# A change to a kernel

A Trainium2 kernel in raw Bass. Each change is traced through the code before it is run; then its result is given, and at the end why.

## The inputs

From the reference program:

~~~python
D_MODEL = 1024
BATCH = 1
SEQ = 256
DEPTH = 4
N_MIXERS = 3
N_A = (DEPTH + 2) // 3
N_B = (DEPTH + 1) // 3
N_C = DEPTH // 3
ATTN_GROUPS = ((128, 1), (512, 4), (2048, 16))
N_GROUPS = len(ATTN_GROUPS)
HEADS_PER_GROUP = 16
HEAD_DIM = 64
ROT_DIM = HEAD_DIM // 4
ROPE_THETA = 500000.0
QKV_WIDTH = 3 * N_GROUPS * HEADS_PER_GROUP * HEAD_DIM
ATTN_OUT_WIDTH = HEADS_PER_GROUP * HEAD_DIM
SC_WIDTH = 3
CONF_CONV_WIDTH = 31
FFN_DIM = 2816
FFN_CONV_WIDTH = 3
EPS_RMS = 1e-6
EPS_LN = 1e-5
NEG_INF = -1e30
DEPTH_2 = 1
N_META = 16
A_HEADS = 4
A_DK = 64
A_DV = 2 * A_DK
B_HEADS = 4
B_DQ = 128
B_DC = 256
B_DV = 128
IDX_HEADS = 8
IDX_DIM = 64
IDX_TOPK_MAX = 256
REL_BUCKETS = 32
REL_MAX_DIST = 128
N_BIAS_HEADS = A_HEADS + B_HEADS
D_FF = 2816
Q_BLOCK = 128
EPS = 1e-6
A_SCALE = A_DK ** -0.5
B_SCALE = B_DC ** -0.5
N_IN = sum(IN_SIZES)
IN_SPLITS = [int(v) for v in np.cumsum(IN_SIZES)[:-1]]
D_MIX = A_HEADS * A_DV + B_HEADS * B_DV
_drawn_inputs = setup_inputs
def setup_inputs(seed=0):
    out = dict(first_inputs(seed))
    for name, value in second_inputs(seed + 1).items():
        if name != "x":
            out[name + "_2"] = value
    return out
def setup_inputs(seed=0):
    import zlib
    import numpy as np
    out = dict(_drawn_inputs(seed))
    spreads = {}
    factors = {'cc_b_pw1': 7.819,
     'cc_b_dw': 3.794,
     'cc_ln_b': 7.971,
     'cc_b_pw2': 4.695,
     'rel_bias_2': 5.611,
     'ffn1_norm_2': 8.0,
     'mix_norm_2': 7.46,
     'a_q_norm_2': 8.0,
     'a_k_norm_2': 8.0,
     'a_lambda_q2_2': 26.448,
     'a_lambda_k2_2': 22.84,
     'a_subln_2': 200.0,
     'b_kv_norm_2': 8.0,
     'b_q_norm_2': 8.0,
     'ffn2_norm_2': 23.109,
     'a_lambda_q1_2': 8.0,
     'a_lambda_k1_2': 8.0}
    for name, (base, spread) in spreads.items():
        noise = np.random.default_rng([zlib.crc32(name.encode()), seed]).standard_normal(out[name].shape)
        drawn = base * np.exp(spread * noise) if base else spread * noise
        out[name] = __import__('jax').numpy.asarray(drawn.astype(out[name].dtype))
    for name, factor in factors.items():
        out[name] = (out[name] * factor).astype(out[name].dtype)
    return out
~~~

## The kernel

This version passes the check below. Parts that the changes do not touch are left out, as marked.

~~~python
import math
from contextlib import ExitStack
import numpy as np
import concourse.bass as bass
from concourse import mybir
F32 = mybir.dt.float32
F32R = mybir.dt.float32r
BF16 = mybir.dt.bfloat16
I32 = mybir.dt.int32
ALU = mybir.AluOpType
ACT = mybir.ActivationFunctionType
AX = mybir.AxisListType.X
# ... lines 13 to 15 left out
TW = SEQ + META
D = 1024
# ... lines 18 to 26 left out
SW = 256
# ... lines 28 to 31 left out
BUCKETS = 32
# ... lines 33 to 46 left out
def constants():
# ... lines 48 to 55 left out
    half = BUCKETS // 2
    for i in range(SKEW - 1):
# ... lines 58 to 60 left out
        elif n < half:
            b = n
        else:
            large = np.float32(np.log(np.float32(n) / np.float32(half))) / np.float32(math.log(128 / half))
            b = min(half + int(np.float32(large * np.float32(half))), BUCKETS - 1)
# ... lines 66 to 77 left out
TABLES = {"ffn_in": ACT.Silu, "swiglu": ACT.Silu, "cc_in": ACT.Sigmoid, "qk": ACT.Exp}
FIRST_BY_K = ("qk", "sc_ch", "cc_in", "ffn_in", "swiglu", "z")
class Phase:
    def __init__(self, kind, n, kts, src, c0=META, w=SEQ, gain=0, bias=None, scale=1.0, layer=0, no=0):
        self.kind, self.n, self.kts, self.src = kind, n, kts, src
# ... lines 83 to 85 left out
        self.s0, self.off, self.base, self.before, self.prev, self.nxt = 0, 0, {}, None, None, None
        self.ko = kind in FIRST_BY_K
    def slab(self, j):
        return self.s0 + j - self.off
    def slot(self, j):
        return self.slab(j) % 2
# ... lines 92 to 110 left out
def build(nc, A, out):
# ... lines 112 to 136 left out
    for l in range(DEPTH):
        kind = l % 3
        gain = dict(gain=A["mix_norm_post"][l:l + 1, :])
        phases.append(Phase("prenorm", 0, [], None, gain=col["mix_norm_pre"] + l * KD, c0=META, w=SEQ))
# ... lines 141 to 160 left out
        phases.append(Phase("prenorm", 0, [], None, gain=col["ffn_norm_pre"] + l * KD, c0=META, w=SEQ))
        phases.append(Phase("ffn_in", 11, K8, cols(A["ffn_w_in"][l], (0, FF), (SW, SW)), layer=l))
        phases.append(Phase("out", 1, O22, wide(A["ffn_w_out"][l], O22), gain=A["ffn_norm_post"][l:l + 1, :]))
        phases.append(Phase("postnorm", 0, [], None))
    def swiglu(tag, c0, w):
        phases.append(Phase("prenorm", 0, [], None, gain=col[tag + "_norm_2"], c0=c0, w=w))
        g, u = kmajor(A[tag + "_w_gate_2"][0]), kmajor(A[tag + "_w_up_2"][0])
        phases.append(Phase("swiglu", 11, K8, lambda i, j: (g, u)[j][:, :, bass.ds(i * SW, SW)], c0=c0, w=w))
        phases.append(Phase("add", 2, K22, ffn_out(A[tag + "_w_down_2"][0]), c0=c0, w=w, scale=0.5))
    swiglu("ffn1", 0, TW)
    phases.append(Phase("prenorm", 0, [], None, gain=col["mix_norm_2"], c0=0, w=TW))
# ... lines 172 to 178 left out
    swiglu("ffn2", META, SEQ)
    s = 0
    count = dict(t=0, da=2, db=2, mid=0, pre=0, post=0, tok=0, chn=0, hid=0, hh=0, fm=2, fs=2, tap=0, sc=0)
    previous = None
    streams = []
    for ph in phases:
        ph.s0 = s
        ph.off = int(ph.ko and previous is None and count["post"] > 0)
        ph.base = dict(count)
        ph.before = previous
        s += ph.n * ph.spb - ph.off
# ... lines 190 to 198 left out
        if ph.kind == "prenorm":
            count["pre"] += 1
            count["tok" if previous is None else "chn"] += 1
        if ph.kind == "postnorm":
            count["post"] += 1
        ph.follows = None
        if ph.kind in ("add", "postnorm"):
# ... lines 206 to 210 left out
        if ph.kind in ("ffn_in", "swiglu"):
            count["hid"] += KF
            count["hh"] += KF
        if ph.kind == "ffn_in":
# ... lines 215 to 217 left out
        if ph.kind in ("attention", "sc_b", "cc_mid"):
            count["hid"] += KD
        if ph.kind in ("sc_b", "cc_mid"):
            count["hh"] += KD
        if ph.kind in ("ffn_in", "cc_in", "swiglu", "sc_b"):
            count["sc"] += 4 * ph.n
    norm = None
    for ph, after in zip(phases, phases[1:]):
        ph.follows, after.prior, ph.next = after.kind, ph, after
    for ph in phases:
        norm = ph if ph.kind == "prenorm" else norm
        ph.norm = norm
        if ph.kind == "prenorm":
            ph.dense = ph.next
        if ph.kind == "postnorm":
            ph.dense = ph.next.next
    for prev, ph in zip(streams, streams[1:]):
        prev.nxt, ph.prev = ph, prev
    final = Phase("end", 0, [], None)
    final.base, final.before = count, previous
    n_par_loads = par_loads()
    with ExitStack() as ctx:
        def sb(name, shape, dt=F32):
            return ctx.enter_context(nc.sbuf_tensor(name, shape, dt))
        def sem(name):
            return ctx.enter_context(nc.semaphore(name))
        raw = [sb(f"raw{j}", [P, KD, SW]) for j in range(2)]
        w_hi = [sb(f"w_hi{j}", [P, KD, SW], F32R) for j in range(2)]
        w_lo = [sb(f"w_lo{j}", [P, KD, SW], F32R) for j in range(2)]
# ... lines 247 to 250 left out
        base = nc.sbuf_base
# ... lines 252 to 260 left out
        R_Q = region(48 * SEQ * 4)
# ... lines 262 to 267 left out
        w2_by = {kind: [put(f"w2_{part}_{kind}", [P, KD, SW], at + KD * SW * 4 * part, F32R) for part in range(2)]
                 for kind, at in (("ffn_in", R_M), ("sc_ch", R_M), ("cc_in", R_M), ("qk", R_Q + 8704), ("swiglu", R_Q + 8704))}
# ... lines 270 to 283 left out
        spread = put("spread", [P, 3, P], R_Q + 30 * D + D // 4)
# ... lines 285 to 313 left out
        ident = sb("ident", [P, P])
# ... lines 315 to 332 left out
        lexp = small[:, 18:20]
        sub08 = small[:, 20:21]
        rcol, rcol8 = small[:, 44:47], small[:, 48:51]
        gq8, eps_q = small[:, 52:53], small[:, 53:54]
        hstat = sb("hstat", [P, 30])
        hms = hstat[:, 28:30]
        osum, obias, ostd, orstd = cols1[:, 0:4], cols1[:, 4:6], cols1[:, 6:8], cols1[:, 8:10]
        hsum, hbias, hstd, rtok = cols1[:, 10:15], cols1[:, 15:17], cols1[:, 17:20], cols1[:, 20:23]
        relb = small[0:BUCKETS + 1, 32:40]
        iwq = sb("iwq", [P, 16])
        mark = sb("mark", [P, 27])
        warm = sb("warm", [P, 64])
        mstat = sb("mstat", [P, 56])
        top8 = sb("top8", [P, 16])
        ps = ctx.enter_context(nc.psum_tensor("ps", [P, 8, 512], F32))
# ... lines 348 to 354 stand in the diff
        par_landed, par_landed_pool = sem("par_landed"), sem("par_landed_pool")
        pos_landed, lam_landed, rel_landed = sem("pos_landed"), sem("lam_landed"), sem("rel_landed")
        consts_cast, par_turned, par_ready = sem("consts_cast"), sem("par_turned"), sem("par_ready")
        start_set, chain, lam_exp, cc_silu = sem("start_set"), sem("chain"), sem("lam_exp"), sem("cc_silu")
        relw_ready, rel_done, skew_ready, skew_stored, bias_landed = (
            sem("relw_ready"), sem("rel_done"), sem("skew_ready"), [sem(f"skew_stored{j}") for j in range(2)],
            sem("bias_landed"))
        trig_ready, lprod_ready, lam_done, lam_ready = (
            sem("trig_ready"), sem("lprod_ready"), sem("lam_done"), sem("lam_ready"))
        arg_ready = sem("arg_ready")
        sq_ready, sum_done, std_ready, rpre_ready, ahi_ready, a_ready = (
            sem("sq_ready"), sem("sum_done"), sem("std_ready"), sem("rpre_ready"), sem("ahi_ready"), sem("a_ready"))
        h_ready, osq_ready, obias_ready, hT_ready = sem("h_ready"), sem("osq_ready"), sem("obias_ready"), sem("hT_ready")
        scaled, rcol_done, rcol_ready, square_ready = (
            sem("scaled"), sem("rcol_done"), sem("rcol_ready"), sem("square_ready"))
        post_std, post_rstd, out_gained, turned = sem("post_std"), sem("post_rstd"), sem("out_gained"), sem("turned")
        hsq_ready, hst_ready, hag_ready, hms_ready, hstd_ready, rtok_ready = (
            sem("hsq_ready"), sem("hst_ready"), sem("hag_ready"), sem("hms_ready"), sem("hstd_ready"), sem("rtok_ready"))
        spread_ready, row_done, row_ready = sem("spread_ready"), sem("row_done"), sem("row_ready")
# ... lines 374 to 406 left out
        def bodies(eng, n, body, ko=False):
            lo = 1 if ko else 0
            if ko:
                body(0, False)
            if n > lo + 1:
                with eng.Fori(lo, n - 1) as i:
                    body(i, False)
            body(n - 1, True)
        def slot_free(eng, ph, i, j):
# ... lines 416 to 418 left out
            if ph.off and isinstance(i, int) and (i, j) in ((0, 1), (1, 0)):
# ... lines 420 to 438 left out
        def first_slab_from(ph):
            return {"attention": 1, "cc_mid": 1, "sc_b": 3, "ffn_in": 6}[ph.prior.kind]
# ... lines 441 to 458 left out
        def slab_view(t, ph, j, slot):
            if ph.kind in ("out", "v"):
                return wide_view(t[slot], ph.kts[j])
            if ph.kind == "ckv" and j == 1:
                return t[slot][:, :, 0:72]
            return t[slot][:, 0:ph.kts[j], :]
# ... lines 465 to 492 left out
        def gn_squares(act, n):
            for k, src in enumerate(norms[n][0]):
                slot = tiles_before[n] + k
                if slot >= KD:
                    owner = max(m for m in range(len(norms)) if tiles_before[m] <= slot - KD)
                    act.wait_ge(gn_sum, owner + 1)
                act.activation(work[:, slot % KD, 0:src.shape[-1]], src, ACT.Square).then_inc(gn_sq, 1)
# ... lines 500 to 548 left out
        def load_table(act, func):
            loaded[0] += 1
            act.activation(warm[:, loaded[0]:loaded[0] + 1], ident[:, 0:1], func)
# ... lines 552 to 615 left out
        def mix2_vector(dve, B, link):
# ... lines 617 to 646 left out
            def weigh(n):
# ... lines 648 to 650 left out
                if n < 8:
# ... lines 652 to 655 left out
                    dve.tensor_scalar(diag2[b][0], ident[:], s2_rinv[b][:, 0:1], None, ALU.mult)
                    dve.wait_ge(s2_part, n + 1)
                    dve.tensor_scalar(diag2[b][1], ident[:], s2_lam[b], -1.0, ALU.mult, ALU.mult).then_inc(s2_prob, 1)
# ... lines 659 to 667 left out
            def low_a(u):
# ... lines 669 to 671 left out
                dve.scalar_tensor_tensor(out=hid_lo[:, head, cols_q], in0=ps[:, 1 + 2 * (u % 2), 0:P], scalar=sub08,
                                         in1=hid_hi[:, head, cols_q].bitcast(F32), op0=ALU.mult, op1=ALU.subtract
                                         ).then_inc(oa_lo, 1)
            def low_b(n):
# ... lines 676 to 678 left out
                dve.tensor_tensor(hid_lo[:, 4 + head, cols_q], ps[:, 7, 0:P], hid_hi[:, 4 + head, cols_q].bitcast(F32),
                                  ALU.subtract).then_inc(ob_lo, 1)
# ... lines 681 to 730 left out
        def mix2_tensor(pe, B):
# ... lines 732 to 749 left out
            for k, (k0, kn) in enumerate(KT):
                for c in range(2):
                    mm = pe.transpose(ps[0:kn, (4, 5, 7)[k], c * P:(c + 1) * P], z[:, 16 + c, k0:k0 + kn], ident[:])
# ... lines 753 to 755 left out
            def scores(n):
# ... lines 757 to 760 left out
                if n < 8:
                    for m in range(2):
                        pe.matmul(ps[:, 2 * b + m, 0:w], ident[:], rel2[:, head, TW - w:TW], start=True, stop=False,
# ... lines 764 to 774 left out
            def turn(n):
# ... lines 776 to 778 left out
                for k, (k0, kn) in enumerate(KT[:2 + q]):
# ... lines 780 to 783 left out
                    else:
                        mm = pe.transpose(o, expd[b][0][:, k0:k0 + kn], ident[:])
# ... lines 786 to 814 left out
            def turn_a(u):
# ... lines 816 to 818 left out
                pe.transpose(ps[:, 1 + 2 * (u % 2), 0:P], o_tok[:, u, :], ident[:]).then_inc(oa_turned, 1)
# ... lines 820 to 835 left out
        def load_params(eng, share, landed):
            row, n = 0, 0
            for name, rows in param_rows():
                src = A[name]
                pieces = []
                if name in ("a_q_norm_2", "a_k_norm_2"):
                    for half in range(2):
                        pieces.append((p_stage[row % P:row % P + 1, row // P, half * HD:(half + 1) * HD], src))
# ... lines 844 to 859 left out
        def _(sp):
            xv = A["x"][0].rearrange("(t p) d -> p t d", p=P)
            sp.dma_start(ident[:], A["const"][:, C_IDENT:C_IDENT + P]).then_inc(ident_landed, 16)
            for t in range(2):
                sp.dma_start(h_tok[:, t, :], xv[:, t, :]).then_inc(x_landed, 16)
            cst = A["const"]
            sp.dma_start(blk64[:], cst[:, C_BLK:C_BLK + P]).then_inc(const_landed, 16)
            sp.dma_start(freq, cst[:, C_FREQ:C_FREQ + 2]).then_inc(const_landed, 16)
            sp.dma_start(mask_f[:], cst[:, C_MASK:C_MASK + 1024]).then_inc(const_landed, 16)
            sp.dma_start(pos_i[:], A["positions"].to_broadcast([P, SEQ])).then_inc(pos_landed, 16)
            for k, name in enumerate(("a_lambda_q1_2", "a_lambda_q2_2", "a_lambda_k1_2", "a_lambda_k2_2")):
                sp.dma_start(lvec[:, k:k + 1], A[name].rearrange("a d -> d a")).then_inc(lam_landed, 16)
            load_params(sp, 0, par_landed)
            sp.wait_ge(start_set, 1)
            sp.dma_start(relb[0:BUCKETS, :], A["rel_bias_2"]).then_inc(rel_landed, 16)
            for ph in phases:
                if not ph.n:
                    continue
                if ph.kind == "ckv":
                    sp.wait_ge(skew_stored[0], 16)
                    sp.wait_ge(skew_stored[1], 16)
                    sp.wait_ge(tile_done, ph.prior.base["t"])
                    skew = bass.AP(scratch.tensor, P - 1, [[N_BIAS * SKEW - 1, P], [SKEW, N_BIAS], [1, TW]])
                    sp.dma_start(rel2, skew).then_inc(bias_landed, 16)
                    sp.dma_start(tmp2[:, 0, :], A["const"][:, C_CAUSAL:C_CAUSAL + TW]).then_inc(bias_landed, 16)
                    sp.dma_start(uk[:], A["b_w_uk_2"][0].rearrange("h d c -> d h c")).then_inc(u_landed, 16)
                    sp.dma_start(uv[:], A["b_w_uv_2"][0].rearrange("h (c p) d -> p (h c) d", p=P)).then_inc(u_landed, 16)
                if ph.prev is rel_phase:
                    sp.wait_ge(hid_ready, rel_phase.base["hid"])
                    sp.dma_start(hot[:, 0:SKEW - 1], A["const"][0:BUCKETS + 1, C_HOT:C_HOT + SKEW - 1]
                                 ).then_inc(hot_landed, 16)
                def load(i, j, first=False):
                    src = ph.src(i, j)
                    if not first:
                        sp.wait_ge(lo_ready, i * ph.spb + (ph.slab(j) - 1))
                    sp.dma_start(slab_view(raw, ph, j, ph.slot(j)), src).then_inc(raw_landed[ph.slot(j)], 16)
                if ph.kind in ("z", "cc_in"):
                    for i in range(ph.n):
                        for j in range(ph.spb):
                            if i or j >= ph.off:
                                load(i, j)
                    continue
                if ph.kind == "out":
                    if ph.bias is not None:
                        sp.wait_ge(h_ready, 4 * ph.base["post"])
                        sp.dma_start(b_row[:], ph.bias.to_broadcast([P, D])).then_inc(bias_row_landed, 16)
                    for j in range(ph.spb):
                        load(0, j)
                        if j == first_slab_from(ph):
                            sp.wait_ge(tile_done, ph.base["t"])
                            sp.dma_start(raw2[:], ph.nxt.src(0, 0)).then_inc(raw2_landed, 16)
                    sp.wait_ge(hid_ready, ph.base["hid"])
                    if ph.base["post"]:
                        sp.wait_ge(h_ready, 4 * ph.base["post"])
                    sp.dma_start(g_row[:], ph.gain.to_broadcast([P, D])).then_inc(gain_landed, 16)
                    if ph.next.next.w == TW:
                        sp.dma_start(m_stage[:], A["meta_tokens_2"]).then_inc(meta_landed, 16)
                    continue
                lo = 0
                if ph.off:
                    load(0, 1)
                    lo = 1
                if ph.s0 == 0:
                    for j in range(2):
                        load(0, j, first=True)
                    lo = 1
                if ph.n > lo + 1:
                    with sp.Fori(lo, ph.n) as i:
                        for j in range(ph.spb):
                            load(i, j)
                elif ph.n > lo:
                    for j in range(ph.spb):
                        load(lo, j)
            sp.wait_ge(out_copied, 4)
            sp.dma_start(out[0].rearrange("(t p) d -> p t d", p=P), y_out[:]).then_inc(out_stored, 16)
            sp.wait_ge(out_stored, 16)
        @block.scalar
        def _(act):
            load_params(act, 1, par_landed)
            act.wait_ge(ident_landed, 16)
            act.wait_ge(const_landed, 48)
            act.copy(identb[:], ident[:]).then_inc(consts_cast, 1)
# ... lines 942 to 951 left out
            def split_hi(ph, i, j):
                act.wait_ge(raw_landed[ph.slot(j)], (i * (ph.spb // 2) + (ph.slab(j) // 2 + 1)) * 16)
                slot_free(act, ph, i, j)
                o, src = slab_view(w_hi, ph, j, ph.slot(j)), slab_view(raw, ph, j, ph.slot(j))
# ... lines 956 to 958 left out
                act.copy(o, src).then_inc(hi_ready, 1)
            def first_slab_hi(out):
                act.wait_ge(raw2_landed, 16 * (out.base["post"] + 1))
                act.wait_ge(hid_ready, out.base["hid"])
                act.copy(w2_by[out.nxt.kind][0][:], raw2[:]).then_inc(hi2_ready, 1)
            def split_ahead(ph, i, is_last):
                if not is_last:
                    split_hi(ph, i + 1, 0)
                elif ph.nxt is not None:
                    split_hi(ph.nxt, 0, ph.nxt.off)
# ... lines 969 to 977 left out
            for ph in phases:
                B = ph.base
                if ph.kind == "prenorm" and ph.before is None:
                    n, w = B["pre"], ph.w
                    if n:
                        rel_copies(act, ph.prior)
                    if n:
                        act.wait_ge(lo2_ready, B["post"])
                    for k in range(KD):
                        act.wait_ge(turned, KD * B["tok"] + k + 1)
# ... lines 988 to 994 left out
                    if ph.dense.off:
                        split_hi(ph.dense, 1, 0)
                    act.wait_ge(hms_ready, 2 * B["tok"] + 2)
# ... lines 998 to 1007 left out
                    if not ph.dense.off:
                        split_hi(ph.dense, 1, 0)
                    act.wait_ge(row_done, B["tok"] + 1)
                    act.copy(rpre[:, 0:w], ps[:, 7, 0:w]).then_inc(row_ready, 1)
                elif ph.kind == "prenorm":
                    n, c0, w = B["pre"], ph.c0, ph.w
# ... lines 1014 to 1018 left out
                    split_hi(ph.dense, 0, 1)
                    split_hi(ph.dense, 1, 0)
# ... lines 1021 to 1067 left out
                elif ph.kind == "out":
                    q0 = 4 * B["post"]
# ... lines 1070 to 1077 left out
                    def root(t, done):
                        act.wait_ge(osq_ready, q0 + done)
                        act.wait_ge(obias_ready, 2 * B["post"] + t + 1)
# ... lines 1081 to 1105 left out
                elif ph.kind == "ffn_in":
# ... lines 1107 to 1128 left out
                elif ph.kind in ("swiglu", "cc_in"):
                    w = ph.w
                    def body(i, is_last):
                        split_second(ph, i)
                        for j in range(2):
# ... lines 1134 to 1136 left out
                            if ph.kind == "swiglu":
# ... lines 1138 to 1237 left out
        def _(dve):
# ... lines 1239 to 1255 left out
            dve.tensor_copy(fold[0:HD], ident[0:HD, 0:HD])
            dve.tensor_copy(fold[HD:P], ident[HD:P, HD:P]).then_inc(fold_ready, 1)
# ... lines 1258 to 1262 left out
            link(dve.tensor_scalar(trig[0][:], trig[0][:], ROUND, None, ALU.subtract))
# ... lines 1264 to 1276 left out
            dve.tensor_scalar(trs[:, 0, :], trs[:, 1, :], 0.125, None, ALU.mult)
            dve.tensor_copy(halves(trc[:, 1, :]), by_parity(trig[5][:]))
            dve.tensor_scalar(halves(trc[:, 0, :]), by_parity(trig[5][:]), 0.125, None, ALU.mult).then_inc(tables_ready, 1)
            dve.wait_ge(par_ready, 2)
            dve.tensor_scalar(gq8, par[:, col["a_q_norm_2"]:col["a_q_norm_2"] + 1], 0.125, None, ALU.mult)
            dve.tensor_scalar(sub08, par[:, col["a_subln_2"]:col["a_subln_2"] + 1], (1.0 - LAM_INIT) * OA_SCALE, None, ALU.mult)
            dve.wait_ge(lam_exp, 1)
            dve.scalar_tensor_tensor(out=lam, in0=lexp[:, 0:1], scalar=LAM_INIT, in1=lexp[:, 1:2], op0=ALU.add,
                                     op1=ALU.subtract).then_inc(lam_ready, 1)
            dve.wait_ge(lam_ready, 1)
            def split_lo(ph, i, j):
                o, src, hi = (slab_view(t, ph, j, ph.slot(j)) for t in (w_lo, raw, w_hi))
                if ph.kind == "out" and j == 1:
                    dve.wait_ge(hi_half, ph.base["post"] + 1)
                    dve.tensor_tensor(o[:, 0:2, :], src[:, 0:2, :], hi[:, 0:2, :].bitcast(F32), ALU.subtract
                                      ).then_inc(lo_half, 1)
# ... lines 1293 to 1302 stand in the diff
                dve.tensor_tensor(lo[:], raw2[:], hi[:].bitcast(F32), ALU.subtract).then_inc(lo2_ready, 1)
            def split_ahead(ph, i, is_last):
# ... lines 1305 to 1311 stand in the diff
                if not ph.first_by_k(i):
                    split_lo(ph, i, 1)
            def ahead(ph, i, is_last):
                if not ph.first_by_k(i):
                    split_ahead(ph, i, is_last)
            def a_low(pre, k):
                dve.wait_ge(ahi_ready, KD * pre.base["pre"] + k + 1)
                if pre.before is None and pre.w == TW:
                    dve.wait_ge(hT_ready, k + 1)
                src = turned_h(k, pre.w) if pre.before is None else h[:, k, pre.c0:pre.c0 + pre.w]
                hi, lo = a_hi[:, k, 0:pre.w], a_lo[:, k, 0:pre.w]
                if pre.follows == "qk":
                    src, hi, lo = by_parity(src), halves(hi), halves(lo)
                dve.scalar_tensor_tensor(out=lo, in0=src, scalar=par[:, pre.gain + k:pre.gain + k + 1],
                                         in1=hi.bitcast(F32), op0=ALU.mult, op1=ALU.subtract).then_inc(a_ready, 1)
# ... lines 1327 to 1341 left out
            def gain(post, n):
                dve.wait_ge(osq_ready, 4 * post + n + 1)
                if n == 3:
                    dve.wait_ge(h_ready, 4 * post + 1)
                dve.tensor_tensor(gained[n % 3][:], out_chunk(n), g_row[:, (n // 2) * 512:(n // 2 + 1) * 512], ALU.mult
                                  ).then_inc(out_gained, 1)
            def residual(post, n):
                dve.wait_ge(out_gained, 4 * post + n + 1)
                dve.scalar_tensor_tensor(out=h_chunk(n), in0=gained[n % 3][:], scalar=orstd[:, n % 2:n % 2 + 1],
                                         in1=h_chunk(n), op0=ALU.mult, op1=ALU.add).then_inc(h_ready, 1)
            split_lo(streams[0], 0, 0)
            split_lo(streams[0], 0, 1)
            for ph in phases:
                B = ph.base
                if ph.kind == "prenorm":
                    n, w = B["pre"], ph.w
                    def moments(c):
                        at = 12 * (c % 2) + 6 * (c // 2)
                        dve.bn_stats(hstat[:, at:at + 6], h_chunk(c)).then_inc(hst_ready, 1)
                    def mean_square(t):
                        dve.wait_ge(hst_ready, 4 * B["tok"] + 4)
                        dve.bn_aggr(hstat[:, 24 + 2 * t:26 + 2 * t], hstat[:, 12 * t:12 * t + 12]).then_inc(hag_ready, 1)
                    def mean_square_end(t):
                        dve.wait_ge(hag_ready, 2 * B["tok"] + 2)
                        mean = hstat[:, 24 + 2 * t:25 + 2 * t]
                        dve.scalar_tensor_tensor(out=hms[:, t:t + 1], in0=mean, scalar=mean, in1=hstat[:, 25 + 2 * t:26 + 2 * t],
                                                 op0=ALU.mult, op1=ALU.add).then_inc(hms_ready, 1)
                    def mean_squares():
                        mean_square(0)
                        mean_square(1)
                        mean_square_end(0)
                        mean_square_end(1)
                    def factors():
# ... lines 1375 to 1380 stand in the diff
                            op.then_inc(spread_ready, 1)
                    if ph.before is not None:
                        for k in range(KD):
                            a_low(ph, k)
                    elif not n:
                        dve.wait_ge(x_landed, 32)
                        for k in range(KD):
                            a_low(ph, k)
                            if k < 4:
                                moments(k)
                        mean_squares()
                        factors()
                    else:
                        a_low(ph, 0)
                        a_low(ph, 1)
                        gain(B["post"] - 1, 3)
                        a_low(ph, 2)
                        residual(B["post"] - 1, 3)
                        for k in range(3, KD):
                            a_low(ph, k)
                            if k < KD - 1:
# ... lines 1402 to 1408 stand in the diff
                    if ph.before is None:
                        if w == TW:
                            dve.wait_ge(hstd_ready, B["tok"] + 2)
                            link(dve.reciprocal(rtok[0:META, 2:3], hstd[0:META, 2:3]))
                            op = dve.tensor_scalar(spread[0:META, 2, 0:META], ident[0:META, 0:META], rtok[0:META, 2:3], None,
                                                   ALU.mult).then_inc(spread_ready, 1)
                        split_lo(ph.dense, 1, 0)
                        dve.wait_ge(row_ready, B["tok"] + 1)
                    else:
                        split_lo(ph.dense, 1, 0)
                        dve.wait_ge(std_ready, B["chn"] + 1)
                        dve.reciprocal(rpre[:, 0:w], std[:, 0:w]).then_inc(rpre_ready, 1)
                        dve.wait_ge(rpre_ready, B["chn"] + 1)
                elif ph.kind == "postnorm":
                    def factor(t):
                        dve.wait_ge(post_std, 2 * B["post"] + t + 1)
                        dve.reciprocal(orstd[:, t:t + 1], ostd[:, t:t + 1]).then_inc(post_rstd, 1)
                        dve.wait_ge(post_rstd, 2 * B["post"] + t + 1)
                    gain(B["post"], 2)
                    factor(0)
                    residual(B["post"], 0)
                    factor(1)
                    residual(B["post"], 1)
                    residual(B["post"], 2)
# ... lines 1433 to 1488 left out
                elif ph.kind == "out":
# ... lines 1490 to 1500 left out
                    dve.wait_ge(gain_landed, 16 * (B["post"] + 1))
                    gain(B["post"], 0)
                    gain(B["post"], 1)
# ... lines 1504 to 1527 left out
                elif ph.kind == "attention":
# ... lines 1529 to 1540 left out
                    def low(k):
                        dve.wait_ge(o_hi, h0 + k + 1)
                        dve.tensor_tensor(by_parity(hid_lo[:, k, 0:SEQ]), halves(ps[:, 6 + k % 2, 0:SEQ]),
                                          by_parity(hid_hi[:, k, 0:SEQ]).bitcast(F32), ALU.subtract).then_inc(hid_ready, 1)
# ... lines 1545 to 1559 left out
                elif ph.kind == "ffn_in":
# ... lines 1561 to 1582 left out
                elif ph.kind in ("swiglu", "cc_in"):
# ... lines 1584 to 1589 left out
                    def body(i, is_last):
# ... lines 1591 to 1594 left out
                        for j in range(2):
                            dve.wait_ge(drained_a, i * 2 + (B["da"] + j + 1))
                            if ph.kind == "swiglu":
# ... lines 1598 to 1600 left out
                        for j in range(2):
                            dve.wait_ge(tile_done, i * 4 + (B["t"] + 3 + j))
                            dve.wait_ge(scaled, i * 4 + (B["sc"] + 3 + j))
                            if ph.kind == "swiglu":
# ... lines 1605 to 1655 left out
                elif ph.kind == "cc_mid":
# ... lines 1657 to 1671 left out
                    def moments(t, half):
                        at = 16 + 12 * t + 6 * half
                        return dve.bn_stats(cstat[:, at:at + 6], ps[:, 2 * t + half, :])
# ... lines 1675 to 1686 left out
                        dve.reciprocal(cstat[:, 12 + t:13 + t], cstat[:, 14 + t:15 + t]).then_inc(cc_rstd, 1)
                    for half in range(2):
                        for t in range(2):
                            dve.wait_ge(cc_rstd, t + 1)
                            dve.tensor_scalar(xn[:, t, half * 512:(half + 1) * 512], ps[:, 2 * t + half, :],
                                              cstat[:, 2 * t:2 * t + 1], cstat[:, 12 + t:13 + t], ALU.subtract, ALU.mult
                                              ).then_inc(cc_norm, 1)
                    for k in range(KD):
                        dve.wait_ge(hid_hi_ready, B["hh"] + k + 1)
                        dve.tensor_tensor(hid_lo[:, k, 0:SEQ], work[:, k, 0:SEQ], hid_hi[:, k, 0:SEQ].bitcast(F32),
                                          ALU.subtract).then_inc(hid_ready, 1)
                elif ph.kind == "mix2":
                    mix2_vector(dve, B, link)
        @block.gpsimd
        def _(pool):
# ... lines 1702 to 1708 stand in the diff
                            if ph.kind == "ffn_in":
                                pool.wait_ge(silu_ready, i * 2 + (B["fs"] + j + 1))
                                pool.wait_ge(drained_b, i * 2 + (B["db"] + j + 1))
                                pool.tensor_tensor(hs[:, j, 0:w], sg[:, j, 0:w], cv[:, 2 + j, :], ALU.mult
                                                   ).then_inc(hid_mul, 1)
                                pool.wait_ge(hid_mul, i * 2 + (B["fm"] + j + 1))
                            else:
                                pool.wait_ge(drained_b, i * 2 + (B["db"] + j + 1))
                            hi = hid_hi[:, bass.ds(i * 2 + j, 1), 0:w].rearrange("p a t -> p (a t)")
                            lo = hid_lo[:, bass.ds(i * 2 + j, 1), 0:w].rearrange("p a t -> p (a t)")
                            pool.tensor_copy(hi, hs[:, j, 0:w]).then_inc(hid_hi_ready, 1)
                            pool.wait_ge(hid_hi_ready, i * 2 + (B["hh"] + j + 1))
                            pool.tensor_tensor(lo, hs[:, j, 0:w], hi.bitcast(F32), ALU.subtract).then_inc(hid_ready, 1)
                    bodies(pool, ph.n, body)
                elif ph.kind == "cc_in":
# ... lines 1724 to 1727 left out
                    pool.wait_ge(row_ready, B["tok"])
# ... lines 1729 to 1736 left out
                elif ph.kind == "sc_b":
                    for k in range(KD):
                        pool.wait_ge(hid_hi_ready, B["hh"] + k + 1)
                        pool.tensor_tensor(hid_lo[:, k, 0:SEQ], work[:, k, 0:SEQ], hid_hi[:, k, 0:SEQ].bitcast(F32),
                                           ALU.subtract).then_inc(hid_ready, 1)
# ... lines 1742 to 1765 left out
        def _(pe):
# ... lines 1767 to 1769 left out
            for t in range(n_par_tiles):
                r = min(P, n_par - t * P)
                mm = pe.transpose(ps[:, 4 + t // 4, (t % 4) * P:(t % 4) * P + r], p_stage[0:r, t, :], ident[0:r, 0:r])
# ... lines 1773 to 1787 left out
            def slab_split(ph, i, j):
                pe.wait_ge(lo_ready, i * ph.spb + (ph.slab(j) + 1))
            for ph in phases:
# ... lines 1791 to 1793 left out
                elif ph.ko:
                    w = TW if ph.kind == "z" else ph.w
                    pre = ph.norm
                    n, tok = pre.base["pre"], pre.before is None
                    h0 = 4 * (pre.base["post"] - 1)
# ... lines 1799 to 1801 left out
                    def turn_tokens(k, t):
                        at = w - SEQ + t * P
                        return pe.transpose(ps[:, 4 + k % 4, at:at + P], h_tok[:, t, k * P:(k + 1) * P], ident[:])
                    def turn_meta(k):
                        if w == TW:
                            if k == 0:
                                pe.wait_ge(meta_landed, 16)
                            pe.transpose(ps[:, 4 + k % 4, 0:META], m_stage[:, k * P:(k + 1) * P], ident[0:META, 0:META])
# ... lines 1810 to 1815 left out
                    def keep_on(count):
                        if n and pre.prior not in gaps:
                            for _ in range(count):
                                pe.matmul(ps[:, 3, :], identb[:], maskb[:, 0:512], start=True, stop=True)
                    if tok:
                        if n:
# ... lines 1822 to 1824 left out
                            pe.wait_ge(h_ready, h0 + 1)
# ... lines 1826 to 1828 left out
                        if n:
                            keep_on(3)
                            pe.wait_ge(h_ready, h0 + 2)
# ... lines 1832 to 1837 left out
                        if n and pre.prior in gaps:
                            pe.wait_ge(skew_ready, rel_heads[gaps.index(pre.prior)][-1] + 1)
                    if ph.off:
                        wh, wl = w2_by[ph.kind]
                        pe.wait_ge(lo2_ready, pre.base["post"])
                    else:
                        wh, wl = w_hi[ph.slot(0)], w_lo[ph.slot(0)]
                        slab_split(ph, 0, 0)
                    bank_free(ph, 0, 0)
                    bank_free(ph, 0, 1)
                    for k in range(KD):
# ... lines 1849 to 1859 left out
                        if n and tok and k == 1:
                            pe.wait_ge(out_gained, h0 + 4)
                            turn_later(3)
                        if n and tok and k == 2:
                            pe.wait_ge(h_ready, h0 + 4)
                            turn_later(4)
                        if tok and (2 if n else 1) <= k < 5:
                            turn_later(k + 3)
                    def squares_sum():
                        for k in range(KD):
                            pe.wait_ge(sq_ready, KD * pre.base["chn"] + k + 1)
                            mm = pe.matmul(ps[:, 7, 0:w], ones[:], work[:, k, 0:w], start=(k == 0), stop=(k == KD - 1))
                        mm.then_inc(sum_done, 1)
                    def spread_row():
                        pe.wait_ge(spread_ready, pre.base["tok"] + 1)
                        if w == TW:
                            pe.wait_ge(hT_ready, KD)
                            pe.matmul(ps[:, 7, 0:META], ones[0:META, :], spread[0:META, 2, 0:META], start=True, stop=True)
                        for t in range(2):
                            at = w - SEQ + t * P
                            o, src = ps[:, 7, at:at + P], spread[:, t, :]
                            if ph.kind == "qk":
                                o, src = halves(ps[:, 7, 0:SEQ])[:, :, t * HD:(t + 1) * HD], by_parity(src)
                            mm = pe.matmul(o, ones[:], src, start=True, stop=True)
                        mm.then_inc(row_done, 1)
                    if not tok:
                        squares_sum()
                    def tile(i, j):
                        c, slot = slice((j % 2) * P, (j % 2 + 1) * P), ph.slot(j // 2)
# ... lines 1889 to 1902 stand in the diff
                    tile(None, 3)
                    with pe.Fori(1, ph.n) as i:
                        for j in range(4):
                            if j % 2 == 0:
                                slab_split(ph, i, j // 2)
                            tile(i, j)
                    if ph.kind == "qk":
                        pe.wait_ge(row_ready, pre.base["tok"] + 1)
                        for t in range(2):
                            mm = pe.transpose(ps[:, 6, 32 * t:32 * t + 32], rpre[0:32, t * P:(t + 1) * P], ident[0:32, 0:32])
                        mm.then_inc(rcol_done, 1)
                elif ph.kind == "v":
                    with pe.Fori(0, ph.n) as i:
                        for j in range(2):
                            slab_split(ph, i, j)
                            wh, wl = wide_view(w_hi[ph.slot(j)], 4), wide_view(w_lo[ph.slot(j)], 4)
# ... lines 1919 to 1929 left out
                elif ph.kind == "sc_b":
                    with pe.Fori(0, ph.n) as i:
                        for j in range(4):
                            if j % 2 == 0:
                                slab_split(ph, i, j // 2)
                            bank_free(ph, i, j)
                            c = slice((j % 2) * P, (j % 2 + 1) * P)
                            for k in range(KD):
                                mm = mm3(ps[:, j, 0:SEQ], w_hi[ph.slot(j // 2)][:, k, c], w_lo[ph.slot(j // 2)][:, k, c],
                                         a_hi[:, k, 0:SEQ], a_lo[:, k, 0:SEQ], k == 0, k == KD - 1)
                            mm.then_inc(tile_done, 1)
                elif ph.kind == "out":
                    kf = sum(ph.kts[0::2])
                    pe.wait_ge(row_ready, B["tok"])
                    for j in range(ph.spb):
                        if j == 1:
                            pe.wait_ge(lo_half, B["post"] + 1)
                        else:
                            slab_split(ph, 0, j)
                        k0 = sum(ph.kts[j % 2:j:2])
                        wh, wl = wide_view(w_hi[ph.slot(j)], ph.kts[j]), wide_view(w_lo[ph.slot(j)], ph.kts[j])
                        for t in range(2):
                            n, c = 2 * (j % 2) + t, slice(t * P, (t + 1) * P)
                            for k in range(ph.kts[j]):
                                if j == 1 and t == 0 and k == 2:
                                    slab_split(ph, 0, 1)
# ... lines 1956 to 1963 left out
                elif ph.kind == "add":
# ... lines 1965 to 1969 left out
                    with pe.Fori(0, ph.n) as i:
                        for pair in range(2):
                            k0 = 0
                            for part in range(ph.spb // 2):
                                s = ph.spb // 2 * pair + part
                                slab_split(ph, i, s)
                                for t in range(2):
# ... lines 1977 to 1980 left out
                                    for k in range(ph.kts[s]):
                                        if j == 0 and ph.spb == 6:
                                            pe.wait_ge(hid_ready, B["hid"] - kf + k0 + k + 1)
                                        mm = mm3(ps[:, 4 + j, 0:w], w_hi[ph.slot(s)][:, k, c], w_lo[ph.slot(s)][:, k, c],
# ... lines 1985 to 1991 left out
                elif ph.kind == "ckv":
                    pe.wait_ge(rpre_ready, ph.norm.base["chn"] + 1)
                    for t, (t0, tn) in enumerate(KT):
                        mm = pe.transpose(ps[0:tn, 6, 32 * t:32 * t + 32], rpre[0:32, t0:t0 + tn], ident[0:32, 0:32])
                    mm.then_inc(rcol_done, 1)
                    for j in range(3):
                        if j % 2 == 0:
                            slab_split(ph, 0, j // 2)
                        bank_free(ph, 0, j)
                        c = slice((j % 2) * P, (j % 2 + 1) * P)
                        for k in range(KD):
                            mm = mm3(ps[:, j, 0:TW], w_hi[ph.slot(j // 2)][:, k, c], w_lo[ph.slot(j // 2)][:, k, c],
# ... lines 2004 to 2007 left out
                    for q in range(2):
                        c = slice(META + q * P, META + (q + 1) * P)
                        for k in range(KD):
                            mm = mm3(ps[:, 3, 8 * q:8 * q + 8], a_hi[:, k, c], a_lo[:, k, c],
                                     w_hi[ph.slot(1)][:, k, HD:HD + 8], w_lo[ph.slot(1)][:, k, HD:HD + 8], k == 0, k == KD - 1)
                    mm.then_inc(tile_done, 1)
                    gn_sums(pe, 3)
                elif ph.kind == "va":
                    for j in range(4):
                        if j % 2 == 0:
                            slab_split(ph, 0, j // 2)
                        bank_free(ph, 0, j)
                        parts = [(META, 0)] if j % 2 == 0 else [(META + P, 0), (0, SW)]
                        for t0, c0 in parts:
                            c = slice(t0, t0 + P)
                            for k in range(KD):
                                mm = mm3(ps[:, j, c0:c0 + SW], a_hi[:, k, c], a_lo[:, k, c],
                                         w_hi[ph.slot(j // 2)][:, k, :], w_lo[ph.slot(j // 2)][:, k, :], k == 0, k == KD - 1)
# ... lines 2026 to 2035 left out
                elif ph.kind == "attention":
# ... lines 2037 to 2053 left out
                    def turn(n):
                        for x in range(2):
# ... lines 2056 to 2058 left out
                            for c in range(4):
                                mm = pe.transpose(ps[:, 4 + x, c * P:(c + 1) * P], prob[:, 2 * (n % 2) + x, c * P:(c + 1) * P],
                                                  ident[:])
# ... lines 2062 to 2087 left out
                elif ph.kind == "cc_mid":
# ... lines 2089 to 2100 left out
                    def turn(t, k):
                        return pe.transpose(ps[:, 2 * t + k // 4, (k % 4) * P:(k % 4 + 1) * P],
                                            cacc[:, k, t * P:(t + 1) * P], ident[:])
# ... lines 2104 to 2123 left out
                    for n in range(4):
                        pe.matmul(out_chunk(n), ident[:], b_row[:, (n // 2) * 512:(n // 2 + 1) * 512], start=True, stop=False)
                    for k in range(KD):
# ... lines 2127 to 2131 left out
                        for t in range(2):
                            mm = pe.transpose(ps[:, (0, 2, 1, 3)[k % 4], t * P:(t + 1) * P], xn[:, t, k * P:(k + 1) * P], ident[:])
# ... lines 2134 to 2136 left out
            for t in range(2):
                for k in range(KD):
                    h_wait(pe, final, k)
                    mm = pe.transpose(ps[:, 2 * t + k // 4, (k % 4) * P:(k % 4 + 1) * P],
                                      h[:, k, META + t * P:META + (t + 1) * P], ident[:])
# ... lines 2142 to 2164 left out
~~~

## The check

Each version is built for the chip and then run in the instruction-level simulator with its race detector on. The run must end, and the outputs must be finite and agree with the reference within bounds. A version can fail by a data race, a semaphore race, a deadlock, NaN or inf, wrong values, a read of memory that it has not written, or a refusal by the build. The simulator fills memory that was never written with NaN and refuses most reads of bytes that still belong to an earlier tile.

## Change 1, to the kernel above

~~~diff
--- before.py
+++ after.py
@@ -348,7 +348,7 @@
         raw_landed = [sem(f"raw_landed{j}") for j in range(2)]
         hi_ready, lo_ready, mid_used = sem("hi_ready"), sem("lo_ready"), sem("mid_used")
         hi_half, lo_half = sem("hi_half"), sem("lo_half")
-        raw2_landed, hi2_ready, lo2_ready, lo_first = sem("raw2_landed"), sem("hi2_ready"), sem("lo2_ready"), sem("lo_first")
+        raw2_landed, hi2_ready, lo2_ready, lo_second = sem("raw2_landed"), sem("hi2_ready"), sem("lo2_ready"), sem("lo_second")
         tile_done, drained_a, drained_b = sem("tile_done"), sem("drained_a"), sem("drained_b")
         x_landed, ident_landed, const_landed = sem("x_landed"), sem("ident_landed"), sem("const_landed")
         hot_landed = sem("hot_landed")
@@ -1293,10 +1293,10 @@
                     o, src, hi = o[:, 2:, :], src[:, 2:, :], hi[:, 2:, :]
                 dve.wait_ge(hi_ready, i * ph.spb + (ph.slab(j) + 1))
                 dve.tensor_tensor(o, src, hi.bitcast(F32), ALU.subtract).then_inc(lo_ready, 1)
-            def split_low_half(ph, half):
-                o, src, hi = (slab_view(t, ph, 1, ph.slot(1))[:, 4 * half:4 * half + 4, :] for t in (w_lo, raw, w_hi))
+            def split_low_half(ph):
+                o, src, hi = (slab_view(t, ph, 1, ph.slot(1))[:, 0:4, :] for t in (w_lo, raw, w_hi))
                 dve.wait_ge(hi_ready, ph.slab(1) + 1)
-                dve.tensor_tensor(o, src, hi.bitcast(F32), ALU.subtract).then_inc((lo_first, lo_ready)[half], 1)
+                dve.tensor_tensor(o, src, hi.bitcast(F32), ALU.subtract).then_inc(lo_ready, 1)
             def first_slab_lo(out):
                 dve.wait_ge(hi2_ready, out.base["post"] + 1)
                 hi, lo = w2_by[out.nxt.kind]
@@ -1305,7 +1305,7 @@
                 if not is_last:
                     split_lo(ph, i + 1, 0)
                 elif ph.nxt is not None and ph.nxt.off:
-                    split_low_half(ph.nxt, 0)
+                    split_low_half(ph.nxt)
                 elif ph.nxt is not None:
                     split_lo(ph.nxt, 0, 0)
             def split_second(ph, i):
@@ -1375,6 +1375,8 @@
                         dve.wait_ge(hstd_ready, B["tok"] + 1)
                         dve.reciprocal(rtok[:, 0:2], hstd[:, 0:2]).then_inc(rtok_ready, 1)
                         dve.wait_ge(rtok_ready, B["tok"] + 1)
+                        if n and w != TW:
+                            return
                         for t in range(2):
                             op = dve.tensor_scalar(spread[:, t, :], ident[:], rtok[:, t:t + 1], None, ALU.mult)
                         if w != TW:
@@ -1402,7 +1404,6 @@
                                 dve.wait_ge(h_ready, 4 * B["post"] - 3 + (k - 3))
                                 moments(k - 3)
                         mean_squares()
-                        split_low_half(ph.dense, 1)
                         factors()
                     if n and not ph.dense.off:
                         split_lo(ph.dense, 0, 1)
@@ -1702,7 +1703,17 @@
             load_params(pool, 2, par_landed_pool)
             for ph in phases:
                 B = ph.base
-                if ph.kind in ("ffn_in", "swiglu"):
+                if ph.kind == "prenorm" and ph.dense.off:
+                    o, src, hi = (slab_view(t, ph.dense, 1, ph.dense.slot(1))[:, 4:8, :] for t in (w_lo, raw, w_hi))
+                    pool.wait_ge(hi_ready, ph.dense.slab(1) + 1)
+                    pool.wait_ge(h_ready, 4 * B["post"])
+                    pool.tensor_tensor(o, src, hi.bitcast(F32), ALU.subtract).then_inc(lo_second, 1)
+                    if ph.w != TW:
+                        pool.wait_ge(rtok_ready, B["tok"] + 1)
+                        for t in range(2):
+                            op = pool.tensor_scalar(spread[:, t, :], ident[:], rtok[:, t:t + 1], None, ALU.mult)
+                        op.then_inc(spread_ready, 1)
+                elif ph.kind in ("ffn_in", "swiglu"):
                     w = ph.w
                     def body(i, is_last):
                         for j in range(2):
@@ -1889,14 +1900,11 @@
                         bank_free(ph, 0 if i is None else i, j)
                         for k in range(KD):
                             if ph.off and i is None and j == 2 and k == 4:
-                                slab_split(ph, 0, 1)
+                                pe.wait_ge(lo_second, pre.base["post"])
                             mm = mm3(ps[:, j, 0:w], w_hi[slot][:, k, c], w_lo[slot][:, k, c],
                                      a_hi[:, k, 0:w], a_lo[:, k, 0:w], k == 0, k == KD - 1)
                         mm.then_inc(tile_done, 1)
-                    if ph.off:
-                        pe.wait_ge(lo_first, pre.base["post"])
-                    else:
-                        slab_split(ph, 0, 1)
+                    slab_split(ph, 0, 1)
                     tile(None, 2)
                     if tok:
                         spread_row()
~~~

### Trace

Step 1. The hunks in order.
- Semaphore `lo_first` disappears and `lo_second` appears.
- `split_low_half(ph)` now does only k-tiles 0:4 of slab (0,1) into `w_lo`. It increments `lo_ready`, where half 0 used to increment `lo_first`.
- DVE `split_ahead` calls it without the half argument.
- `factors()` returns early when `n and w != TW`, before the two `spread` writes.
- The DVE call for half 1 in the prenorm branch is removed.
- Pool gains a prenorm branch when `ph.dense.off`. It does tiles 4:8 of `w_lo` from `raw` and `w_hi`, with `lo_second` incremented. For `w != TW` it also writes `spread` and increments `spread_ready`.
- PE now does `slab_split(ph, 0, 1)` before tile 2, and waits `lo_second` at j == 2, k == 4.

Step 2. Removed names. `lo_first` was incremented by DVE half 0 and waited on by PE before tile 2. Both sites change. The printed lines show no other user.

Step 3. Slab numbers for a phase with `off = 1`. `slab(j)` is `s0 + j - off`, so slab(1) = s0 and slab(0) = s0-1. The (0,0) weights go through `raw2` and have no number. Before this phase `lo_ready` has s0 increments, for slabs 0 to s0-1. The increment for (0,1) makes it s0+1, and the one for (1,0) makes it s0+2. `s += ph.n * ph.spb - ph.off` agrees, so the total count is preserved: one increment of `lo_ready` per numbered slab, before and after the change.

Step 4. PE waits. Before tile 2, `slab_split(ph, 0, 1)` waits `lo_ready >= s0+1`, which the first-half increment meets. With w_lo tiles 0:4 ready, k = 0..3 can be read. At k == 4 PE waits `lo_second >= pre.base["post"]`. The first off phase is layer 0's `ffn_in`, with post = 1, and Pool has incremented once. Each later postnorm is followed by one token prenorm whose dense phase has off = 1, up to post = 8 at the ffn1 `swiglu`. Count and threshold match. Tile 3 follows on the same queue. Closed for PE.

Step 5. `lo_ready` has another reader: the SP loader. What does it take the increment to mean? `load(i, j)` does `sp.wait_ge(lo_ready, i * ph.spb + (ph.slab(j) - 1))` and then overwrites `raw[ph.slot(j)]`. By hand for layer 0's `ffn_in` (spb 2, n 11):
- load(0,1): slab s0, slot s0%2, waits for s0-1.
- Fori trip i = 1, j = 0: slab s0+1, slot (s0-1)%2, waits 2 + (s0-1) - 1 = s0.
- Trip i = 1, j = 1: slab s0+2, slot s0%2, waits 2 + s0 - 1 = s0+1.
- Middle trip i = 5, j = 1: waits s0+9, for slab s0+10 over slab s0+8, whose full split is counted.
- Last trip i = 10, j = 1: waits s0+19, for slab s0+20 over slab s0+18, likewise full.

So slab s0+2 is loaded into the very buffer that holds slab s0, once `lo_ready` is s0+1. In the old code that value came after half 1, with half 0 earlier on the same engine. Now it comes after tiles 0:4 only.

Step 6. Who still needs `raw[s0%2]` at that point? Pool reads `src = raw[slot(1)][:, 4:8, :]` in its new branch. Its waits are `hi_ready >= slab(1)+1` and `h_ready >= 4 * B["post"]`. The second is met only after `residual(B["post"] - 1, 3)`, which runs inside DVE's prenorm. The DVE increment to s0+1 comes from `split_ahead` at the end of the preceding `out` phase, ahead of the postnorm residuals. Pool's read therefore comes late, after the wait value is already available to SP.

Step 7. Does anything else hold SP back? During the `out` phase SP waits on `hid_ready`, on earlier `h_ready` (4 * `ph.base["post"]` of the out phase, one norm earlier) and issues the gain load. All of that precedes the next phase's loads. In the `ffn_in` pass only the `lo_ready` waits of `load`, and in layer 0 a `hid_ready` wait already met in the `out` phase, stand before the DMA, and neither s0 nor s0+1 depends on Pool. `lo_second` is waited on only by PE, and SP does not wait on PE there. For `z` and `cc_in` the Python loop uses the same `load`, with the same numbers. The DMA of slab s0+2 and Pool's read of tiles 4:8 of slab s0 are unordered.

Step 8. Effect. The DMA writes [128, 8, 256] fp32, 1 MiB, while the remaining `out` work, postnorm and the first part of prenorm run before Pool reads. The values would probably be those of a later slab minus `w_hi` of slab s0, finite and wrong. The missing order is on the printed lines whatever the timing, so the race detector has a pair to report first.

Step 9. `w_hi` in the same slot: the next ScalarE copy into it belongs to slab s0+2 and goes through `slot_free`, partly left out. PE finishes with slab s0 only after `lo_second`, so a wait on the tile count would cover Pool's read. The deciding lines are left out, and no fault is claimed.

Step 10. `spread`. DVE returns early exactly for n > 0, w != TW, and Pool's condition is `dense.off` with w != TW. Both name the token prenorms after the first with w != TW, so `spread_ready` rises once each time. Pool waits `rtok_ready >= tok+1` for `rtok[:, 0:2]`. When w == TW, DVE writes all three parts as before. Counts are consistent.

Step 11. Legality and cycles. Pool's operands are all in SBUF (`raw`, `w_hi`, `w_lo`, `ident`, `rtok`, `spread`); the Trainium skill's GPSIMD reference bars only PSUM. Pool waits on DVE's residual and rtok. In the printed lines DVE waits on `row_ready` only after producing both, so no cycle shows.

Step 12. Weighing. The `raw` overwrite arises in every off phase, first at layer 0's `ffn_in`, and no printed wait orders it. Wrong values would be its consequence, but the unordered DMA write against Pool's read should be reported first. The forecast is a data race on `raw[slot]`, tiles 4:8.

Verdict before the run: it fails with a data race (chance of passing: 4 in 100).

### Result

The version failed with a data race.

~~~text
RaceCondition: Single-core race (core 0)
READ(raw0) without proper synchronization with prior op WRITE(raw0) that updates raw_landed0 to 352, but this READ only waited on raw_landed0 >= 336. The prior op is SDMA packets on HWDGE queue of SP (qSPDynamicHW) engines 0,1,2,3,4,5,6,7,8,9,10,11,12,13,14,15 (#66 on engine 0).
Prior Instruction I-233 :  SP DMACopy out=[dt.float32@raw0_set:[[2048, 128], [256, 8], [1, 256]], R64[SP_bcreg0_lo:SP_bcreg0_hi]] in=[dt.float32@in_ffn_w_in_dram_set:R[SP_tmp_231][[5632, 128], [720896, 8], [1, 256]], R64[SP_bcreg0_lo:SP_bcreg0_hi]] queue=qSPDynamicHW mode=Copy oob_is_err=True cce_op=AluOpType.bypass single_packet=False ant_dge_precooked=True  update:S[raw_landed0]+=16
Current Instruction I-7036 :  PL TensorTensor wait:S[h_ready]>=4 out=[dt.float32r@w_lo0_set+1024:[[2048, 128], [1, 1024]]] in=[dt.float32@raw0_set+1024:[[2048, 128], [1, 1024]], dt.float32@w_hi0_set+1024:[[2048, 128], [1, 1024]]] op=AluOpType.subtract  update:S[lo_second]++1
~~~

## Trying a fix

Steps 5 to 7 found this fault. I-7036 is Pool's `lo_second` subtraction, waiting `h_ready` 4; `raw_landed0` 352 is the `ffn_w_in` reload of slab s0+2, while 336 is slab s0. SP must wait for `lo_second` before load (1, 1) in every off phase.

~~~diff
--- before.py
+++ after.py
@@ -893,4 +893,6 @@
                     if not first:
                         sp.wait_ge(lo_ready, i * ph.spb + (ph.slab(j) - 1))
+                    if ph.off and isinstance(i, int) and (i, j) == (1, 1):
+                        sp.wait_ge(lo_second, ph.base["post"])
                     sp.dma_start(slab_view(raw, ph, j, ph.slot(j)), src).then_inc(raw_landed[ph.slot(j)], 16)
                 if ph.kind in ("z", "cc_in"):
@@ -919,5 +921,7 @@
                 if ph.off:
                     load(0, 1)
-                    lo = 1
+                    load(1, 0)
+                    load(1, 1)
+                    lo = 2
                 if ph.s0 == 0:
                     for j in range(2):
~~~

Load (1, 1) now follows Pool's read. Peeling trip 1 leaves load (1, 0) early, so ScalarE's `split_hi(ph.dense, 1, 0)` is not held up; the `z` and `cc_in` loops use the same `load`. Pool's increment needs `hi_ready` and the fourth residual, neither of which needs slab s0+2, so no cycle shows. `lo_second` counts equal `post`. The remaining risk is a left-out user of the `spread` bytes or of `w_hi` in `slot_free`. Chance of passing: 83 in 100.

The patched version passed the check.

The run confirms that `lo_second` before `load(1, 1)` gives SP the missing order; the patched version was not run on a chip. The fault is cured and no part of the change is lost. What goes is the overlap of that DMA with Pool's read. "SP must wait for `lo_second`" names one way: a wait for a tile count that PE raises after `lo_second` would also order the DMA. No run tested the `cc_in` path alone.

## Why change 1 failed

The deciding rule comes from the code: `load` takes a count of `lo_ready` to mean that the raw buffer is free, so every read of that buffer has to be finished before the count, or be waited for separately.

In the kernel before the change, DVE raised `lo_ready` only with half 1, after both of its reads of `raw`.

The Trainium skill's overview says that engines synchronise only through semaphores, so a chip could subtract `w_hi` from the wrong slab (not run).

The trace in hindsight. The forecast was right, and by the real cause. Steps 5 to 7 decided it and hold, save for one remark in step 7: `z` does not have the same numbers. `w2_by` has no entry for `z`, and PE looks one up wherever `ph.off` is set, so `off` is 0 there and this race does not arise. For `cc_in` the remark holds. The message fits with s0 = 40: 21 loads into `raw0` up to slab 40, the 22nd being slab 42. The phase and the tiles that step 12 forecast are the ones in the message.

Step 6 rests on left-out lines for where DVE calls `split_ahead` in the `out` phase. Step 9 left `slot_free` open, and the patched version does not settle it: there `load(1, 1)` waits for `lo_second`, and `split_hi` waits for `raw_landed`, so the copy into `w_hi` for slab s0+2 follows Pool's read whatever `slot_free` does.

To carry over. When part of a read moves to another engine under a new semaphore, look up every waiter on the old semaphore, above all the loader that takes it as permission to overwrite the source, and check that it is also ordered after the moved read, by its own wait or through another engine.
